# A change to a kernel

A Trainium2 kernel in raw Bass. Each change is traced through the code before it is run; then its result is given, and at the end why.

## The inputs

From the reference program:

~~~python
D_MODEL = 1024
BATCH = 1
SEQ = 256
DEPTH = 2
LRU_WIDTH = D_MODEL // 2
LRU_HEADS = 8
LRU_HEAD_DIM = LRU_WIDTH // LRU_HEADS
CONV_WIDTH = 4
LRU_C = 8.0
RWKV_WIDTH = D_MODEL // 2
RWKV_HEAD_DIM = 64
RWKV_HEADS = RWKV_WIDTH // RWKV_HEAD_DIM
DECAY_LORA = 64
AAA_LORA = 64
GATE_LORA = 128
RWKV_IN = 3 * RWKV_WIDTH + DECAY_LORA + AAA_LORA + GATE_LORA
EVEN_IN = 2 * LRU_WIDTH + RWKV_IN
GN_EPS = 64e-5
DIFF_HEAD_DIM = 64
DIFF_HEADS = D_MODEL // (2 * DIFF_HEAD_DIM)
DIFF_V_DIM = 2 * DIFF_HEAD_DIM
QKV_DIM = 2 * DIFF_HEADS * 2 * DIFF_HEAD_DIM + DIFF_HEADS * DIFF_V_DIM
ROPE_DIM = DIFF_HEAD_DIM // 4
ROPE_THETA = 500000.0
Q_BLOCK = 128
FFN_DIM = 2816
N_EXPERTS = 8
TOP_K = 2
EXPERT_DIM = 3584
RMS_EPS = 1e-6
F32 = jnp.float32
HEAD_DIM = 64
H_MLA = 8
H_MOBA = 8
MLA_WIDTH = H_MLA * HEAD_DIM
MOBA_WIDTH = H_MOBA * HEAD_DIM
D_MIX = MLA_WIDTH + MOBA_WIDTH
Q_LORA = 256
KV_LORA = 128
NOPE_DIM = 64
ROPE_DIM_2 = 32
V_DIM = HEAD_DIM
QK_DIM = NOPE_DIM + ROPE_DIM_2
def setup_inputs(seed=0):
    out = dict(first_inputs(seed))
    for name, value in second_inputs(seed + 1).items():
        if name != "x":
            out[name + "_2"] = value
    return out
def setup_inputs(seed=0):
    import zlib
    import numpy as np
    out = dict(_drawn_inputs(seed))
    spreads = {}
    factors = {'e_gate_a_b': 8.0,
     'e_gate_x_b': 8.0,
     'e_k_k': 5.003,
     'e_k_a': 2.867,
     'e_gn_w': 3.784,
     'e_gn_b': 3.861,
     'o_k_norm': 3.204,
     'o_lambda_q1': 2.719,
     'o_subln': 4.035,
     'norm_g_2': 8.0,
     'b_ada_2': 8.0,
     'mla_q_norm_g_2': 8.0,
     'mla_w_uq_2': 2.847,
     'mla_kv_norm_g_2': 8.0,
     'mla_q_g_2': 8.0,
     'mla_k_g_2': 8.0,
     'moba_q_g_2': 8.0,
     'moba_k_g_2': 8.0,
     'rel_bias_2': 4.944}
    for name, (base, spread) in spreads.items():
        noise = np.random.default_rng([zlib.crc32(name.encode()), seed]).standard_normal(out[name].shape)
        drawn = base * np.exp(spread * noise) if base else spread * noise
        out[name] = __import__('jax').numpy.asarray(drawn.astype(out[name].dtype))
    for name, factor in factors.items():
        out[name] = (out[name] * factor).astype(out[name].dtype)
    return out
~~~

## The kernel

This version passes the check below. Parts that the changes do not touch are left out, as marked.

~~~python
import math
from contextlib import ExitStack
import numpy as np
import concourse.bass as bass
from concourse import mybir
F32 = mybir.dt.float32
F32R = mybir.dt.float32r
I32 = mybir.dt.int32
U32 = mybir.dt.uint32
ALU = mybir.AluOpType
ACT = mybir.ActivationFunctionType
AX = mybir.AxisListType.X
P = 128
T = 256
TT = T // P
D = 1024
KD = D // P
BANK = 512
W = 512
NC4 = W // P
HALF = 64
# ... lines 22 to 25 left out
NE = 8
EF = 3584
E_CHUNKS = [1024, 1024, 1024, 512]
# ... lines 29 to 56 left out
    same = (j // HALF) == (t // HALF)
# ... lines 58 to 70 left out
        join = (j // (2 * s) == t // (2 * s)) & (j % (2 * s) >= s) & (t % (2 * s) < s)
# ... lines 72 to 82 left out
    at, where = 0, {}
# ... lines 84 to 88 left out
BIAS_ROW = 384
# ... lines 90 to 106 left out
        self.bank = []
        self.index = {}
    def add(self, name, who, bank=None):
        self.index[name] = len(self.by)
        self.bank.append(len(self.by) % 8 if bank is None else bank)
        self.by.append(who)
    def emptied_before(self, i):
        earlier = [j for j in range(i) if self.bank[j] == self.bank[i]]
# ... lines 115 to 118 left out
    def filled(self, name):
        return self.index[name] + 1
FFN_CHUNKS = [(0, FFN % BANK)] + [(FFN % BANK + c * BANK, BANK) for c in range(FFN // BANK)]
LEVELS = (2, 4, 8, 16, 32)
# ... lines 123 to 127 left out
def make_plan():
    plan = Plan()
    add = plan.add
# ... lines 131 to 138 left out
    for c in W_IN_ORDER:
# ... lines 140 to 144 left out
        elif c == W_IN_ORDER[3]:
            add("key_sum", "a")
            for u in range(2):
                add(("gate_g", u), "a")
            for u in range(2):
                add(("key_norm", u), "v")
# ... lines 151 to 188 stand in the diff
        add(("w_out", 0, m), "v", 2 + m)
    add(("w_out", 1, 0), "v", 4)
    norm("ffn", 0)
    add(("w_out", 1, 1), "v", 5)
    norm("ffn", 1)
    last = len(FFN_CHUNKS) - 1
# ... lines 195 to 314 left out
PLAN = make_plan()
# ... lines 316 to 318 left out
        self.index = {}
# ... lines 320 to 323 left out
        self.before = []
# ... lines 325 to 329 left out
        pair = self.ring[self.turn % len(self.ring)]
# ... lines 331 to 335 left out
    def add(self, name, dims, src, fill, split=True):
        self.index[name] = len(self.rows)
        self.rows.append((name, dims, src, fill if not split else None))
        if split:
            self.place_next()
            self.split.append(name)
            if fill is None:
                self.firsts += 1
            self.used[name] = ("fill", fill) if fill is not None else ("half", self.firsts)
# ... lines 345 to 418 left out
ZQ = HEAD0 + 512
ZV = ZQ + 1024
# ... lines 421 to 424 left out
    def __call__(self, instruction, to=None):
        sem = self.own if to is None else to
# ... lines 427 to 429 left out
    def twice(self, instruction, sem):
        self.made[sem.num] = self.made.get(sem.num, 0) + 2
        instruction.then_inc(sem, 2)
        self.eng.wait_ge(sem, self.made[sem.num])
# ... lines 434 to 436 left out
def build(nc, I, consts, buckets, out):
# ... lines 438 to 440 left out
    with ctx:
        def sb(name, shape, dt=F32):
            return ctx.enter_context(nc.sbuf_tensor(name, shape, dt))
        def sem(name):
            return ctx.enter_context(nc.semaphore(name))
        X = sb("X", [P, TT, D])
        xn_base = -(-nc.sbuf_base // 32) * 32
        XN = sb("XN", [P, TT, D])
        xt_base = -(-nc.sbuf_base // 32) * 32
        XT = sb("XT", [P, KD, T])
        YT = sb("YT", [P, KD, T])
# ... lines 452 to 462 left out
        bank = ctx.enter_context(nc.psum_tensor("bank", [P, 8 * BANK], F32))
        banks = [bank[:, i * BANK:(i + 1) * BANK] for i in range(8)]
        def R(at, n):
            assert at + n <= 25930
            return BIG[:, 12288 + at:12288 + at + n]
        def cst(name):
            at, n = WHERE[name]
            return CST[:, at:at + n]
        def prm(name, i=0):
            at = PARAM_AT[name] + i
            return PRM[:, at:at + 1]
# ... lines 474 to 479 left out
        filled = sem("bank_filled")
# ... lines 481 to 486 left out
        x_high = sem("x_high_ready")
# ... lines 488 to 511 left out
        lru_done = sem("lru_done")
# ... lines 513 to 523 left out
        decay_arg = sem("lru_decay_arg_ready")
        decay_ready = sem("lru_decay_ready")
        root_arg = sem("lru_root_arg_ready")
        root_ready = sem("lru_root_ready")
        shifted = sem("shifted_ready")
# ... lines 529 to 531 left out
        exps_ready = sem("decay_exps_ready")
        key_squares = sem("key_squares_ready")
        key_roots = sem("key_inverse_norms_ready")
# ... lines 535 to 540 stand in the diff
        gn_var = sem("group_variance_ready")
        gn_root = sem("group_root_ready")
        yT_ready = sem("mixer_result_ready")
# ... lines 544 to 583 left out
        def fill(pe, name):
            i = PLAN.index[name]
            before = PLAN.emptied_before(i)
            if before is not None:
                pe.wait_ge(emptied[before[0]], before[1])
            return banks[PLAN.bank[i]]
        def take(eng, name):
            eng.wait_ge(filled, PLAN.filled(name))
            return banks[PLAN.bank[PLAN.index[name]]]
        def wait_taken(eng, name):
            i = PLAN.index[name]
            who = PLAN.by[i]
            eng.wait_ge(emptied[who], sum(w == who for w in PLAN.by[:i + 1]))
# ... lines 597 to 601 left out
        def wait_used(eng, name):
            how, what = halves.used[name]
            if how == "fill":
                eng.wait_ge(filled, PLAN.filled(what))
# ... lines 606 to 612 left out
        def at_head(tt, h):
            return tt * 8 + h % 2 * 4 + h // 2
        def v3(ap, n):
            return ap.rearrange("p (a b) -> p a b", a=n)
        PS = v3(R(0, CT_RW * T), CT_RW)
        GG = v3(R(3584, 1024), 4)
        BON = v3(R(4608, 1024), 4)
        KB = v3(R(5632, 1024), 4)
        KT = v3(R(6656, 1024), 4)
        QR = R(7680, 2048).rearrange("p (c w t) -> p c w t", c=4, w=2)
        TMK = v3(R(9728, 1024), TT)
        TMT = v3(R(10752, 1024), TT)
        TMV = v3(R(11776, 1024), TT)
# ... lines 626 to 634 left out
        TWX = R(23600, 256)
# ... lines 636 to 638 left out
        LX = v3(YT[:, :, :].rearrange("p a b -> p (a b)")[:, 0:4 * (T + CONV - 1)], 4)
        XC, LG = BIAS[:, 0:4, :], BIAS[:, 4:8, :]
        GA, GX = XT[:, 0:4, :], XT[:, 4:8, :]
        T1, T2 = v3(R(17920, 1024), 4), v3(XN[:, 1, :], 4)
        B1T = v3(R(12800, 1024), 16)
        CB2 = v3(R(14848, 2048), 16)
# ... lines 645 to 659 stand in the diff
        SIL = v3(R(18432, 1024), 2)
        HH = v3(R(19456, 1024), 2)
        E_SIL = v3(R(18432, 1024), 2)
# ... lines 663 to 666 left out
        def split_part(name, at, n, base=big_base):
# ... lines 668 to 681 left out
        XTH = v3(split_part("x_high", 0, 2048, xn_base), KD)
# ... lines 683 to 727 left out
        s_pl = small(16).rearrange("p (c k) -> p c k", c=4)
        s_mean = small(16)
        s_var = small(16)
# ... lines 731 to 742 left out
        s_relb = small(8)
# ... lines 744 to 818 left out
        def e_tile_used(eng, it, q):
# ... lines 820 to 824 left out
            else:
                eng.wait_ge(m_first, it * N_INNER + E_INNER.index((kind, c, j)) + 1)
        def e_load(sp, expert, q):
# ... lines 828 to 836 left out
            sp.dma_start(dst, src).then_inc(m_loaded[q % E_SLOTS], 16)
# ... lines 838 to 844 left out
        def expert_loads(sp):
            sp.wait_ge(low_ready, halves.split.index(("w_o", 1, 1)) + 1)
            for q in range(RAW):
                e_load(sp, 0, q)
            sp.wait_ge(filled, PLAN.filled(("w_o", 1, 1)))
# ... lines 850 to 864 left out
        def bc(a, axis, shape):
            return a.unsqueeze(axis).broadcast_to(shape)
        @block.sync
        def _(sp):
            sp.dma_start(X[:, :, :], I["x"][0].rearrange("(m p) d -> p m d", p=P)).then_inc(x_loaded, 16)
            sp.dma_start(CST[:, 0:P], consts[:, 0:P]).then_inc(ident_loaded, 16)
            for i, (name, dims, src, fill_after) in enumerate(halves.rows):
# ... lines 872 to 876 left out
                elif i >= RAW:
                    before = halves.rows[i - RAW]
                    if before[3] is not None:
                        sp.wait_ge(filled, PLAN.filled(before[3]))
                    else:
                        sp.wait_ge(low_ready, halves.split.index(before[0]) + 1)
                at = i % RAW * HALF_TILE
                dst = BIG[:, at:at + dims[0] * dims[1]].rearrange("p (k n) -> p k n", k=dims[0])
                sp.dma_start(dst, src).then_inc(raw_loaded[i % RAW], 16)
# ... lines 886 to 891 left out
        def _(pool):
# ... lines 893 to 914 left out
            for dst, src in loads:
                pool.dma_start(dst, src, allow_slow_non_contiguous=True).then_inc(small_loaded, 16)
# ... lines 917 to 921 left out
            for dst, name in ((GAW, "e_gate_a_w"), (GXW, "e_gate_x_w")):
                src = I[name][0].rearrange("(c h) i j -> h i c j", h=2)
# ... lines 924 to 929 stand in the diff
            pool.wait_ge(bias_saved, 16)
            pool.wait_ge(lru_done, 1)
            pool.dma_start(BIAS[:, :, :], bass.AP(scratch.tensor, 127, [[BIAS_ROW - 1, P], [P * BIAS_ROW, NE], [1, T]]))\
                .then_inc(bias_loaded, 16)
            inverse_root(1)
            def modulation_weights(first, end):
                for q in range(first, end):
# ... lines 937 to 939 left out
                    for h in range(2):
                        l, n0 = divmod(i * ADA_W + h * 1024, 3 * D)
                        src = I["w_ada_2"][l][k * P:(k + 1) * P, n0:n0 + 1024]
                        pool.dma_start(ADAW[q % ADA_SLOTS][:, h * 1024:(h + 1) * 1024], src)\
                            .then_inc(ada_loaded[q % ADA_SLOTS], 16)
            pool.wait_ge(filled, PLAN.filled(("Up", 0, 1)))
# ... lines 946 to 958 left out
        def _(pe):
            mm = nc.tensor.matmul
# ... lines 961 to 990 left out
            def by_token(name, tile, n, ready=None, between=None):
# ... lines 992 to 1046 left out
            def lru_gates():
                pe.wait_ge(lru_w_loaded, 16 * 4)
                pe.wait_ge(conv_ready, 1)
                for u in range(4):
                    w = (GAW, GXW)[u // 2]
                    b = fill(pe, ("lru_gate", u))
                    for j in range(2):
                        c = 2 * (u % 2) + j
                        last = mm(b[:, j * T:(j + 1) * T], w[:, c, :], XC[:, c, :], start=True, stop=True)
                    last.then_inc(filled, 1)
# ... lines 1057 to 1102 left out
            def rows_by_token(units):
                for u in units:
                    src = (KB, KT, PS[:, 8:12, :])[u // 2]
                    b = fill(pe, ("by_token", u))
                    for c in range(4):
                        last = nc.tensor.transpose(b[:, c * P:(c + 1) * P],
                                                   src[:, c, (u % 2) * P:(u % 2 + 1) * P], IDENT)
                    last.then_inc(filled, 1)
# ... lines 1111 to 1128 left out
            def head_blocks(name, tt, lhs, rhs, n):
                b = [fill(pe, (name, tt, q)) for q in range(2)]
                for c in range(4):
                    for q in range(2):
                        for k in range(2):
                            r, t = slice(HALF * q, HALF * q + HALF), slice(tt * P + HALF * k, tt * P + HALF * k + HALF)
                            last = mm(b[q][HALF * k:HALF * k + HALF, c * n:(c + 1) * n], lhs(r, c, t), rhs(r, c, t),
# ... lines 1136 to 1165 stand in the diff
                            for r in chunks:
# ... lines 1167 to 1174 stand in the diff
                    for h in range(8):
                        for r in chunks:
# ... lines 1177 to 1223 stand in the diff
                    w_out_banks[c] = [fill(pe, ("w_out", c, m)) for m in range(TT)]
                high, low = split_half(pe, ("w_out", c, j))
                for m in range(TT):
                    if m and between is not None:
                        between()
                    t = slice(m * P, (m + 1) * P)
                    for k in range(4):
                        x = 4 * j + k
                        signal = (filled if j else first_half_used if m else None) if k == 3 else None
                        three_passes(w_out_banks[c][m], XTH[:, x, t], high[:, k, :], XTL[:, x, t], low[:, k, :],
# ... lines 1234 to 1636 left out
        def _(v):
# ... lines 1638 to 1641 left out
            MUL, ADD, SUB = ALU.mult, ALU.add, ALU.subtract
# ... lines 1643 to 1651 left out
            def low(n=1):
                for g in range(lows[0], min(lows[0] + n, len(halves.split))):
                    whole = raw(v, halves.split[g])
                    n_ = whole.shape[1]
                    v.wait_ge(high_ready, g + 1)
                    high_at, low_at = halves.pairs[g]
                    V(tt_(WM[low_at][:, 0:n_], whole, WM[high_at][:, 0:n_].bitcast(F32), SUB), low_ready)
                    lows[0] = g + 1
# ... lines 1660 to 1753 left out
            def token_shift(c):
# ... lines 1755 to 1763 left out
                v.sem_inc(shifted, 1)
# ... lines 1765 to 1820 left out
            def lru_decay():
                wait_taken(v, ("lru_gate", 3))
                for c in range(4):
                    V(ts(T1[:, c, :], GA[:, c, :], s_l[5][:, c:c + 1], None, MUL), decay_arg if c == 3 else None)
            def lru_root_argument():
                v.wait_ge(decay_ready, 1)
                V(stt(T2, T1, 1.0, T2, ADD, MUL), root_arg)
            def lru_input():
                v.wait_ge(root_ready, 1)
                V(tt_(T2, T2, GX, MUL))
            def lru_scan(cs):
# ... lines 1832 to 1882 stand in the diff
                V(tt_(XTL[:, c:c + 4, :], YT[:, c:c + 4, :], XTH[:, c:c + 4, :].bitcast(F32), SUB), y_low)
            def parities(a):
                return a.rearrange("p (c q t) -> p q c t", q=2, t=HALF)
            def group_mean(m):
                wait_taken(v, ("O", 2 * m + 1, 1))
                V(tt_(OO[:, m, :], OO[:, m, :], OVAL[:, m, :], ADD))
                V(d.reduce_sum(s_mean[:, 8 * m:8 * m + 8], v3(OO[:, m, :], 8), AX))
                V(ts(s_mean[:, 8 * m:8 * m + 8], s_mean[:, 8 * m:8 * m + 8], 1.0 / 64, None, MUL))
            def group_centred(m):
                heads = v3(OO[:, m, :], 8)
                V(tt_(heads, heads, bc(s_mean[:, 8 * m:8 * m + 8], 2, [P, 8, 64]), SUB))
                V(tt_(GSQ[:, m, :], OO[:, m, :], OO[:, m, :], MUL))
            def group_variance(m):
                var = s_var[:, 8 * m:8 * m + 8]
                V(d.reduce_sum(var, v3(GSQ[:, m, :], 8), AX))
                V(ts(var, var, 1.0 / 64, 64e-5, MUL, ADD), gn_var)
            def group_scaled(m):
                var, heads = s_var[:, 8 * m:8 * m + 8], v3(OO[:, m, :], 8)
                v.wait_ge(gn_root, m + 1)
                V(d.reciprocal(var, var))
                V(tt_(heads, heads, bc(var, 2, [P, 8, 64]), MUL), gn_ready)
            def group_out(m):
                t = slice(m * P, (m + 1) * P)
                b = take(v, ("OT", m))
                v.wait_ge(bonus_shifted, 4)
                for c in range(4):
# ... lines 1909 to 1949 stand in the diff
            add_row(("w_out",), 0, 0)
            add_row(("w_out",), 0, 1)
            low()
            add_row(("w_out",), 1, 0)
            x_out(("ffn", "xT"), lambda i: prm("e_ln_ffn", i), units=(0, 1))
            add_row(("w_out",), 1, 1)
            low()
            x_out(("ffn", "xT"), lambda i: prm("e_ln_ffn", i), units=(2, 3))
# ... lines 1958 to 1976 left out
            def hidden_low(c):
                kt = FFN_CHUNKS[c][1] // P
                for m in range(TT):
                    b = take(v, ("hT", c, m))[:, 0:kt * P].rearrange("p (k s) -> p k s", s=P)
                    x_lows[0] += 1
                    v.wait_ge(x_high, x_lows[0])
# ... lines 1983 to 2392 left out
                def values_out(u):
                    at = 512 * (u < 4) + 2 * (u % 4) * 64
                    b = take(v, ("pair", l, "values", u))[:, 0:260].rearrange("p (m c w) -> p m c w", m=TT, c=2)
                    rcb = s_rcb4[:, u % 2]
                    V(d.reciprocal(rcb, b[:, :, :, 0]))
                    V(tt_(O2[:, :, at:at + P].rearrange("p m (c w) -> p m c w", c=2), b[:, :, :, 1:65],
                          bc(rcb, 3, [P, TT, 2, 64]), MUL), ev)
# ... lines 2400 to 2458 left out
        def _(act):
# ... lines 2460 to 2491 left out
            def root(n, ready, to, a):
                act.wait_ge(ready, n)
                A(f(a, a, ACT.Sqrt), to)
# ... lines 2495 to 2510 left out
            def sigmoids(name, to, biases):
                for u in range(4):
                    b = take(act, (name, u))
                    for j in range(2):
                        c = 2 * (u % 2) + j
                        A(f(to[u // 2][:, c, :], b[:, j * T:(j + 1) * T], ACT.Sigmoid, bias=prm(biases[u // 2], c)),
                          ea if j else None)
            def token_rows(u):
                A(f((TMK, TMT, TMV)[u // 2][:, u % 2, :], take(act, ("by_token", u)), ACT.Copy), ea)
# ... lines 2520 to 2528 left out
            act.wait_ge(shifted, 1)
# ... lines 2530 to 2542 left out
            act.wait_ge(shifted, 2)
# ... lines 2544 to 2547 left out
            A(f(s_kn, take(act, "key_sum")[:, 0:16], ACT.Sqrt), ea)
            for u in range(2):
                b = take(act, ("gate_g", u)).rearrange("p (c t) -> p c t", c=2)
                A(f(GG[:, 2 * u:2 * u + 2, :], b, ACT.Copy), ea)
            high()
            high()
            unshifted(4)
            high()
            for u in (2, 3):
# ... lines 2557 to 2602 stand in the diff
            high()
            act.wait_ge(y_low, 2)
            high()
            x_out(("ffn", "xT"), lambda i: prm("e_ln_ffn", i), units=(0, 1))
# ... lines 2607 to 2664 left out
            def exponentials(u):
                act.wait_ge(maxima, u + 1)
                if u >= 2:
                    act.wait_ge(filled, PLAN.filled(("diff", "weightsT", u - 2, 1)))
                for c in range(2):
                    for m in range(TT):
                        at0, w = (2 * (u % 2) + c) * BANK + m * P, (m + 1) * P
                        q = 32 * (u // 4) + 8 * m + 2 * (u % 4) + c
                        A(f(EE[:, u % 2, c, m * P:m * P + w], bank[:, at0:at0 + w], ACT.Exp,
                            bias=s_nm3[:, u % 2, c, m:m + 1], scale=s_qk[:, q:q + 1]),
                          exps if (c, m) == (1, 1) else None)
                act.sem_inc(emptied["e"], 2)
            def weights_out(u):
                for c in range(2):
                    b = take(act, ("diff", "weightsT", u, c))[:, 0:3 * P].rearrange("p (k q) -> p k q", k=3)
                    if u >= 2 and c == 0:
                        act.wait_ge(filled, PLAN.filled(("diff", "values", u - 2, 1)))
                    A(f(PT[:, u % 2, c], b, ACT.Copy), ea)
            def head_out_squares(u):
                wait_taken(act, ("diff", "values", u, 1))
# ... lines 2685 to 2904 left out
    twice = [np.asarray(inputs[n])[l] for l in range(DEPTH2) for n in ("moba_q_g_2", "moba_k_g_2")]
# ... lines 2906 to 2935 left out
~~~

## The check

Each version is built for the chip and then run in the instruction-level simulator with its race detector on. The run must end, and the outputs must be finite and agree with the reference within bounds. A version can fail by a data race, a semaphore race, a deadlock, NaN or inf, wrong values, a read of memory that it has not written, or a refusal by the build. The simulator fills memory that was never written with NaN and refuses most reads of bytes that still belong to an earlier tile.

## Change 1, to the kernel above

~~~diff
--- before.py
+++ after.py
@@ -151,38 +151,79 @@
         elif c == W_IN_ORDER[4]:
             for u in range(2):
                 add(("bonus", u), "v")
-    for tt in range(TT):
-        for at, name in enumerate(("AB", "CB")):
-            for q in range(2):
-                add((name, tt, q), "v", 4 * tt + 2 * at + q)
-    for tt in range(TT):
+    def inverse_use(n, tt):
+        a = 4 * tt + (2 if n % 2 != tt else 0)
+        for g in range(2):
+            add(("U", n, 2 * tt + g), "a", a + g)
+    def inverse_steps(n, tt):
+        a, b = (4 * tt + (2 if (n % 2 != tt) == flip else 0) for flip in (True, False))
+        for g, at in enumerate((b, a)):
+            add(("dY", n, 2 * tt + g), "v", at)
+            if n < len(LEVELS) - 1:
+                add(("dX", n, 2 * tt + g), "v", at + 1)
+    def pair(name, tt, at):
         for q in range(2):
-            add(("A", tt, q), "v", 2 * tt + q)
+            add((name, tt, q), "v", at + q)
+    def by_token(u, at):
+        add(("by_token", u), "a", at)
+    def values(tt, z, o):
+        add(("ZV", tt), "a", z)
+        add(("OV", tt), "a", o)
+    pair("AB", 0, 0)
+    pair("A", 0, 2)
     for u in range(4):
-        add(("lru_gate", u), "a")
-    for u in (4, 5, 0, 1, 2, 3):
-        add(("by_token", u), "a")
-    for s in LEVELS:
-        for g in range(4):
-            add(("U", s, g), "a")
-        for g in range(4):
-            add(("dY", s, g), "v")
-            if s < LEVELS[-1]:
-                add(("dX", s, g), "v")
-    add("bias", "a", 5)
-    add(("ZV", 0), "a", 6)
-    add(("OV", 0), "a", 7)
-    for c in range(4):
-        for q in range(2 if c else 0):
+        add(("lru_gate", u), "a", u)
+    inverse_use(0, 0)
+    inverse_steps(0, 0)
+    pair("AB", 1, 4)
+    inverse_use(1, 0)
+    inverse_steps(1, 0)
+    pair("A", 1, 6)
+    inverse_use(2, 0)
+    by_token(4, 6)
+    by_token(0, 7)
+    inverse_steps(2, 0)
+    pair("CB", 0, 4)
+    inverse_use(3, 0)
+    inverse_use(0, 1)
+    by_token(2, 4)
+    inverse_steps(3, 0)
+    inverse_steps(0, 1)
+    inverse_use(4, 0)
+    inverse_use(1, 1)
+    inverse_steps(4, 0)
+    values(0, 0, 1)
+    pair("CB", 1, 2)
+    inverse_steps(1, 1)
+    inverse_use(2, 1)
+    add(("SA", 0), "v", 2)
+    inverse_steps(2, 1)
+    add(("dS", 0), "v", 3)
+    for q in range(2):
+        add(("O", 0, q), "a", q)
+    inverse_use(3, 1)
+    by_token(5, 2)
+    for q in range(2):
+        add(("Z", 1, q), "v", q)
+    inverse_steps(3, 1)
+    add(("SA", 1), "v", 2)
+    inverse_use(4, 1)
+    add(("dS", 1), "v", 3)
+    by_token(1, 2)
+    inverse_steps(4, 1)
+    for q in range(2):
+        add(("O", 1, q), "a", q)
+    by_token(3, 3)
+    add("bias", "a", 2)
+    values(1, 7, 5)
+    for c in (2, 3):
+        for q in range(2):
             add(("Z", c, q), "v", q)
         add(("SA", c), "v", 2)
-        if c == 0:
-            add(("ZV", 1), "a", 0)
-            add(("OV", 1), "a", 1)
         if c < 3:
             add(("dS", c), "v", 3)
         for q in range(2):
-            add(("O", c, q), "a", 4 + 2 * (c % 2) + q)
+            add(("O", c, q), "a", 2 * c + q)
     for m in range(TT):
         add(("OT", m), "v", m)
     for m in range(TT):
@@ -535,6 +576,8 @@
         shift_scaled = sem("unshifted_part_ready")
         chunk_ops = sem("chunk_operands_ready")
         inverse_in = sem("inverse_operands_ready")
+        lower_ready = sem("lower_blocks_ready")
+        joins_ready = sem("level_operands_ready")
         state_ready = sem("state_ready")
         gn_ready = sem("group_norm_ready")
         bonus_shifted = sem("bonus_with_norm_shift_ready")
@@ -645,15 +688,15 @@
         AL = v3(R(18944, 1024), 16)
         YI = v3(R(20992, 1024), 16)
         XI = v3(YT[:, 0:4, :].rearrange("p a b -> p (a b)"), 16)
-        AM = v3(R(0, 1024), 16)
+        AM = [v3(R(at, 1024), 16) for at in (0, 13824)]
         UU = v3(XN[:, 0, :], 16)
-        ST = [v3(R(2048, 256), 4), v3(R(5632, 256), 4)]
+        ST = [v3(R(2048, 256), 4), v3(R(22320, 256), 4)]
         ZS = R(2560, 512)
         ZVAL, OVAL = v3(R(0, 1024), TT), v3(R(1024, 1024), TT)
         SAN = R(3072, 512)
-        OO = v3(R(6656, 1024), TT)
+        OO = v3(R(19968, 1024), TT)
         GSQ = v3(R(9728, 1024), TT)
-        DS = v3(R(6144, 256), 4)
+        DS = v3(R(22064, 256), 4)
         ROWB = R(23040, BIAS_ROW)
         BUCK = R(25500, BIAS_ROW)
         ROWS = R(3968, 2 * P)
@@ -924,6 +967,16 @@
                 for h in range(2):
                     pool.dma_start(dst[64 * h:64 * h + 64, :, 64 * h:64 * h + 64], src[h])\
                         .then_inc(lru_w_loaded, 16)
+            def level_operands(tt):
+                q = slice(8 * tt, 8 * tt + 8)
+                pool.wait_ge(lower_ready, tt + 1)
+                for n, s in enumerate(LEVELS):
+                    if n > 1:
+                        pool.wait_ge(filled, PLAN.filled(("U", n - 2, 2 * tt + 1)))
+                    g.tensor_tensor(out=AM[n % 2][:, q, :], in0=AL[:, q, :], op=ALU.mult,
+                                    in1=bc(cst(f"join{s}"), 1, [P, 8, HALF])).then_inc(joins_ready, 1)
+            level_operands(0)
+            level_operands(1)
             wait_taken(pool, "bias")
             rows = scratch.rearrange("h (q i) -> h q i", q=P)
             pool.dma_start(rows, ROWB[0:NE, :].unsqueeze(1).broadcast_to([NE, P, BIAS_ROW])).then_inc(bias_saved, 16)
@@ -1136,30 +1189,35 @@
                                       start=True, stop=True)
                         if c == 3:
                             last.then_inc(filled, 1)
-            for tt in range(TT):
-                for name, src in (("AB", KB), ("CB", KT)):
+            def key_products(name, tt):
+                src = KT if name == "CB" else KB
+                if name == "A":
+                    head_blocks("A", tt, lambda r, c, t: QR[r, c, 0, t], lambda r, c, t: KB[r, c, t], HALF)
+                else:
                     head_blocks(name, tt, lambda r, c, t: src[r, c, t], lambda r, c, t: QR[r, c, :, t], P)
-            for tt in range(TT):
-                head_blocks("A", tt, lambda r, c, t: QR[r, c, 0, t], lambda r, c, t: KB[r, c, t], HALF)
-            lru_gates()
-            pe.wait_ge(shifted, 4)
-            rows_by_token((4, 5, 0, 1, 2, 3))
             chunks = [slice(0, HALF), slice(HALF, P)]
-            for n, s in enumerate(LEVELS):
-                for gr in range(4):
-                    pe.wait_ge(inverse_in, 4 * n + gr + 1)
-                    b = fill(pe, ("U", s, gr))
+            def inverse_use(n, tt):
+                pe.wait_ge(joins_ready, len(LEVELS) * tt + n + 1)
+                for gr in (2 * tt, 2 * tt + 1):
+                    if n:
+                        wait_taken(pe, ("dY", n - 1, gr))
+                    else:
+                        pe.wait_ge(inverse_in, tt + 1)
+                    b = fill(pe, ("U", n, gr))
                     for i in range(4):
                         for r in chunks:
-                            last = mm(b[r, i * HALF:(i + 1) * HALF], AM[r, 4 * gr + i, :], YI[r, 4 * gr + i, :],
-                                      start=True, stop=True)
+                            last = mm(b[r, i * HALF:(i + 1) * HALF], AM[n % 2][r, 4 * gr + i, :],
+                                      YI[r, 4 * gr + i, :], start=True, stop=True)
                     last.then_inc(filled, 1)
-                for gr in range(4):
-                    wait_taken(pe, ("U", s, gr))
+            def inverse_steps(n, tt):
+                for gr in (2 * tt, 2 * tt + 1):
+                    wait_taken(pe, ("U", n, gr))
+                    if n:
+                        wait_taken(pe, ("dX", n - 1, gr))
                     for name in ("dY", "dX"):
-                        if name == "dX" and s == LEVELS[-1]:
+                        if name == "dX" and n == len(LEVELS) - 1:
                             continue
-                        b = fill(pe, (name, s, gr))
+                        b = fill(pe, (name, n, gr))
                         for i in range(4):
                             k = 4 * gr + i
                             lhs, rhs = (XI, UU) if name == "dY" else (UU, XI)
@@ -1167,8 +1225,6 @@
                                 last = mm(b[r, i * HALF:(i + 1) * HALF], lhs[r, k, :], rhs[r, k, :],
                                           start=True, stop=True)
                         last.then_inc(filled, 1)
-            b = fill(pe, "bias")
-            mm(b[0:NE, 0:BIAS_ROW], s_relb[0:32, :], BUCK[0:32, :], start=True, stop=True).then_inc(filled, 1)
             def from_values(tt):
                 for name, w in (("ZV", 0), ("OV", 1)):
                     b = fill(pe, (name, tt))
@@ -1177,47 +1233,105 @@
                             last = mm(b[r, h * 64:(h + 1) * 64], CB2[r, at_head(tt, h), w * HALF:(w + 1) * HALF],
                                       TMV[r, tt, h * 64:(h + 1) * 64], start=True, stop=True)
                     last.then_inc(filled, 1)
-            from_values(0)
-            wait_taken(pe, ("dY", LEVELS[-1], 3))
-            for c in range(4):
+            heads = [(h // 2, h % 2, chunks[h % 2], slice(h * HALF, (h + 1) * HALF)) for h in range(8)]
+            out = {}
+            def from_state(c, b, w, start, stop):
+                r, t0 = chunks[c % 2], slice(c * HALF, (c + 1) * HALF)
+                for p, q, ch, at in heads:
+                    last = mm(b[q][r, p * HALF:(p + 1) * HALF], QR[ch, p, w, t0], ST[c % 2][ch, p, :],
+                              start=start and p == 0, stop=stop and p == 3, skip_group_check=True)
+                    if stop and p == 3:
+                        last.then_inc(filled, 1)
+            def state_values(c):
+                pe.wait_ge(state_ready, c)
+                from_state(c, [fill(pe, ("Z", c, q)) for q in range(2)], 0, True, True)
+            def state_outputs(c):
+                out[c] = [fill(pe, ("O", c, q)) for q in range(2)]
+                if c:
+                    from_state(c, out[c], 1, True, False)
+            def corrections(c):
                 tt, r = c // 2, chunks[c % 2]
-                t0 = slice(c * HALF, (c + 1) * HALF)
-                heads = [(h // 2, h % 2, chunks[h % 2], slice(h * HALF, (h + 1) * HALF)) for h in range(8)]
-                def from_state(b, w, start, stop):
-                    for p, q, ch, at in heads:
-                        last = mm(b[q][r, p * HALF:(p + 1) * HALF], QR[ch, p, w, t0], ST[c % 2][ch, p, :],
-                                  start=start and p == 0, stop=stop and p == 3, skip_group_check=True)
-                        if stop and p == 3:
-                            last.then_inc(filled, 1)
-                out = [fill(pe, ("O", c, q)) for q in range(2)]
-                if c:
-                    pe.wait_ge(state_ready, c)
-                    from_state([fill(pe, ("Z", c, q)) for q in range(2)], 0, True, True)
-                    from_state(out, 1, True, False)
-                    wait_taken(pe, ("Z", c, 1))
-                else:
-                    wait_taken(pe, ("ZV", 0))
+                wait_taken(pe, ("Z", c, 1) if c else ("ZV", 0))
                 z = ZS if c else ZVAL[:, 0, :]
                 b = fill(pe, ("SA", c))
                 for h, (p, q, ch, at) in enumerate(heads):
                     last = mm(b[r, at], YI[r, at_head(tt, h), :], z[r, at], start=h == 0, stop=h == 7,
                               skip_group_check=True)
                 last.then_inc(filled, 1)
-                if c == 0:
-                    from_values(1)
+            def state_change(c):
+                tt, r = c // 2, chunks[c % 2]
                 wait_taken(pe, ("SA", c))
-                if c < 3:
-                    b = fill(pe, ("dS", c))
-                    for p, q, ch, at in heads:
-                        to = b[ch, p * HALF:(p + 1) * HALF]
-                        mm(to, TMK[r, tt, at], SAN[r, at], start=True, stop=False, skip_group_check=True)
-                        last = mm(to, TMT[r, tt, at], TMV[r, tt, at], start=False, stop=True, skip_group_check=True)
-                    last.then_inc(filled, 1)
+                b = fill(pe, ("dS", c))
+                for p, q, ch, at in heads:
+                    to = b[ch, p * HALF:(p + 1) * HALF]
+                    mm(to, TMK[r, tt, at], SAN[r, at], start=True, stop=False, skip_group_check=True)
+                    last = mm(to, TMT[r, tt, at], TMV[r, tt, at], start=False, stop=True, skip_group_check=True)
+                last.then_inc(filled, 1)
+            def outputs(c):
+                tt, r = c // 2, chunks[c % 2]
                 for h, (p, q, ch, at) in enumerate(heads):
-                    last = mm(out[q][r, p * HALF:(p + 1) * HALF], B1T[r, at_head(tt, h), :], SAN[r, at],
+                    last = mm(out[c][q][r, p * HALF:(p + 1) * HALF], B1T[r, at_head(tt, h), :], SAN[r, at],
                               start=c == 0 and p == 0, stop=p == 3, skip_group_check=True)
                     if p == 3:
                         last.then_inc(filled, 1)
+            last_level = len(LEVELS) - 1
+            key_products("AB", 0)
+            key_products("A", 0)
+            lru_gates()
+            inverse_use(0, 0)
+            inverse_steps(0, 0)
+            key_products("AB", 1)
+            inverse_use(1, 0)
+            inverse_steps(1, 0)
+            key_products("A", 1)
+            inverse_use(2, 0)
+            pe.wait_ge(shifted, 4)
+            rows_by_token((4, 0))
+            inverse_steps(2, 0)
+            key_products("CB", 0)
+            inverse_use(3, 0)
+            inverse_use(0, 1)
+            rows_by_token((2,))
+            inverse_steps(3, 0)
+            inverse_steps(0, 1)
+            inverse_use(4, 0)
+            inverse_use(1, 1)
+            inverse_steps(4, 0)
+            from_values(0)
+            key_products("CB", 1)
+            inverse_steps(1, 1)
+            inverse_use(2, 1)
+            wait_taken(pe, ("dY", last_level, 1))
+            corrections(0)
+            inverse_steps(2, 1)
+            state_change(0)
+            state_outputs(0)
+            outputs(0)
+            inverse_use(3, 1)
+            rows_by_token((5,))
+            state_values(1)
+            inverse_steps(3, 1)
+            corrections(1)
+            state_outputs(1)
+            inverse_use(4, 1)
+            state_change(1)
+            rows_by_token((1,))
+            inverse_steps(4, 1)
+            outputs(1)
+            rows_by_token((3,))
+            b = fill(pe, "bias")
+            mm(b[0:NE, 0:BIAS_ROW], s_relb[0:32, :], BUCK[0:32, :], start=True, stop=True).then_inc(filled, 1)
+            from_values(1)
+            wait_taken(pe, ("dY", last_level, 3))
+            for c in (2, 3):
+                state_values(c)
+                state_outputs(c)
+                corrections(c)
+                if c < 3:
+                    state_change(c)
+                else:
+                    wait_taken(pe, ("SA", c))
+                outputs(c)
             w_out_banks = {}
             def w_out_half(c, j, between=None):
                 if j == 0:
@@ -1832,51 +1946,86 @@
                 for c in cs:
                     V(d.tensor_tensor_scan(T1[:, c, :], GA[:, c, :], T2[:, c, :], 0.0, MUL, ADD))
             def lru_gated():
-                v.wait_ge(filled, PLAN.filled(("dY", LEVELS[-1], 3)))
+                v.wait_ge(filled, PLAN.filled(("dY", len(LEVELS) - 1, 3)))
                 V(tt_(YT[:, 0:4, :], T1, LG, MUL), lru_done)
             pair = CST[:, WHERE["before_chunk"][0]:WHERE["before_chunk"][0] + P]
             def blocks_of(tt):
                 return slice(8 * tt, 8 * tt + 8)
-            for tt in range(TT):
-                take(v, ("AB", tt, 1))
-                x = bank[:, 4 * tt * BANK:(4 * tt + 2) * BANK].rearrange("p (i w t) -> p i w t", w=2, t=HALF)
+            def pair_at(name, tt):
+                take(v, (name, tt, 1))
+                at = PLAN.bank[PLAN.index[(name, tt, 0)]] * BANK
+                return bank[:, at:at + 2 * BANK]
+            def products_with_b(tt):
+                x = pair_at("AB", tt).rearrange("p (i w t) -> p i w t", w=2, t=HALF)
                 V(tt_(YI[:, blocks_of(tt), :], x[:, :, 0, :], bc(cst("join1_up"), 1, [P, 8, HALF]), MUL))
                 V.twice(tt_(B1T[:, blocks_of(tt), :], x[:, :, 1, :], bc(cst("until_chunk"), 1, [P, 8, HALF]), MUL), ev)
-                take(v, ("CB", tt, 1))
-                x = bank[:, (4 * tt + 2) * BANK:(4 * tt + 4) * BANK].rearrange("p (i x) -> p i x", x=P)
+            def products_with_k(tt):
+                x = pair_at("CB", tt).rearrange("p (i x) -> p i x", x=P)
                 V.twice(tt_(CB2[:, blocks_of(tt), :], x, bc(pair, 1, [P, 8, P]), MUL), ev)
-            def join(s, gr):
-                q = slice(4 * gr, 4 * gr + 4)
-                V(tt_(AM[:, q, :], AL[:, q, :], bc(cst(f"join{s}"), 1, [P, 4, HALF]), MUL), inverse_in)
-            for tt in range(TT):
+            def inverse_start(tt):
                 q = blocks_of(tt)
-                take(v, ("A", tt, 1))
-                x = bank[:, 2 * tt * BANK:(2 * tt + 2) * BANK].rearrange("p (q x) -> p q x", q=2)[:, :, 0:4 * HALF]
+                x = pair_at("A", tt).rearrange("p (q x) -> p q x", q=2)[:, :, 0:4 * HALF]
                 after = cst("after_chunk").unsqueeze(1).unsqueeze(1).broadcast_to([P, 2, 4, HALF])
                 V.twice(tt_(AL[:, q, :].rearrange("p (q c) t -> p q c t", q=2),
                             x.rearrange("p q (c t) -> p q c t", c=4), after, MUL), ev)
+                v.sem_inc(lower_ready, 1)
                 V(tt_(XI[:, q, :], AL[:, q, :], bc(cst("join1"), 1, [P, 8, HALF]), MUL))
                 V(tt_(XI[:, q, :], bc(cst("ident_chunk"), 1, [P, 8, HALF]), XI[:, q, :], SUB))
-                V(tt_(YI[:, q, :], bc(cst("ident_chunk"), 1, [P, 8, HALF]), YI[:, q, :], SUB))
-                join(LEVELS[0], 2 * tt)
-                join(LEVELS[0], 2 * tt + 1)
+                V(tt_(YI[:, q, :], bc(cst("ident_chunk"), 1, [P, 8, HALF]), YI[:, q, :], SUB), inverse_in)
+            def inverse_steps(n, tt):
+                for gr in (2 * tt, 2 * tt + 1):
+                    q = slice(4 * gr, 4 * gr + 4)
+                    b = v3(take(v, ("dY", n, gr))[:, 0:4 * HALF], 4)
+                    V(tt_(YI[:, q, :], YI[:, q, :], b, SUB), ev)
+                    if n < len(LEVELS) - 1:
+                        b = v3(take(v, ("dX", n, gr))[:, 0:4 * HALF], 4)
+                        V(tt_(XI[:, q, :], XI[:, q, :], b, SUB), ev)
+            def rows_of(c):
+                return slice(64 * (c % 2), 64 * (c % 2) + 64)
+            def parities(a):
+                return a.rearrange("p (c q t) -> p q c t", q=2, t=HALF)
+            def values_summed(c):
+                r = rows_of(c)
+                take(v, ("Z", c, 1))
+                wait_taken(v, ("ZV", c // 2))
+                by_parity = bank[r, 0:2 * BANK].rearrange("p (q x) -> p q x", q=2)[:, :, 0:4 * HALF]
+                V.twice(tt_(parities(ZS[r, :]), by_parity.rearrange("p q (c t) -> p q c t", c=4),
+                            parities(ZVAL[r, c // 2, :]), ADD), ev)
+            def corrections_out(c):
+                r = rows_of(c)
+                V(ts(SAN[r, :], take(v, ("SA", c))[r, :], -1.0, None, MUL), ev)
+            def next_state(c):
+                b = v3(take(v, ("dS", c))[:, 0:4 * HALF], 4)
+                if c:
+                    V(tt_(DS, b, ST[c % 2], ADD), ev)
+                else:
+                    V(d.tensor_copy(DS, b), ev)
+                V(tt_(ST[(c + 1) % 2], DS, bc(s_pl[:, :, c], 2, [P, 4, HALF]), MUL), state_ready)
+            products_with_b(0)
+            inverse_start(0)
+            inverse_steps(0, 0)
+            products_with_b(1)
+            inverse_steps(1, 0)
+            inverse_start(1)
+            inverse_steps(2, 0)
+            products_with_k(0)
+            inverse_steps(3, 0)
+            inverse_steps(0, 1)
+            inverse_steps(4, 0)
+            products_with_k(1)
+            inverse_steps(1, 1)
             lru_decay()
+            corrections_out(0)
+            inverse_steps(2, 1)
+            next_state(0)
             V(tt_(GX, GX, XC, MUL))
-            for n, s in enumerate(LEVELS):
-                for gr in range(4):
-                    q = slice(4 * gr, 4 * gr + 4)
-                    b = v3(take(v, ("dY", s, gr))[:, 0:4 * HALF], 4)
-                    V(tt_(YI[:, q, :], YI[:, q, :], b, SUB), ev)
-                    if s < LEVELS[-1]:
-                        b = v3(take(v, ("dX", s, gr))[:, 0:4 * HALF], 4)
-                        V(tt_(XI[:, q, :], XI[:, q, :], b, SUB), ev)
-                        join(LEVELS[n + 1], gr)
-                if n == 1:
-                    lru_root_argument()
-                elif n == 2:
-                    lru_input()
-                elif n == 3:
-                    lru_scan((0, 1))
+            values_summed(1)
+            inverse_steps(3, 1)
+            corrections_out(1)
+            lru_root_argument()
+            next_state(1)
+            inverse_steps(4, 1)
+            low()
             def y_lows(c):
                 x_lows[0] += 1
                 v.wait_ge(x_high, x_lows[0])
@@ -1909,41 +2058,27 @@
                     V(stt(YT[:, 4 + c, t], b[:, c * P:(c + 1) * P], prm("e_gn_w", c), BON[:, c, t], MUL, ADD),
                       ev if c == 3 else None)
                 V(tt_(YT[:, 4:8, t], YT[:, 4:8, t], GG[:, :, t], MUL), yT_ready if m else None)
-            lru_scan((2, 3))
+            values_summed(2)
+            lru_input()
+            corrections_out(2)
+            lru_scan((0,))
+            next_state(2)
+            lru_scan((1, 2))
+            values_summed(3)
+            lru_scan((3,))
+            corrections_out(3)
             lru_gated()
-            for c in range(4):
-                r = slice(64 * (c % 2), 64 * (c % 2) + 64)
-                if c:
-                    take(v, ("Z", c, 1))
-                    wait_taken(v, ("ZV", c // 2))
-                    by_parity = bank[r, 0:2 * BANK].rearrange("p (q x) -> p q x", q=2)[:, :, 0:4 * HALF]
-                    V.twice(tt_(parities(ZS[r, :]), by_parity.rearrange("p q (c t) -> p q c t", c=4),
-                                parities(ZVAL[r, c // 2, :]), ADD), ev)
-                if c == 2:
-                    group_mean(0)
-                V(ts(SAN[r, :], take(v, ("SA", c))[r, :], -1.0, None, MUL), ev)
-                if c == 2:
-                    group_centred(0)
-                elif c == 3:
-                    group_variance(0)
-                if c < 3:
-                    b = v3(take(v, ("dS", c))[:, 0:4 * HALF], 4)
-                    if c:
-                        V(tt_(DS, b, ST[c % 2], ADD), ev)
-                    else:
-                        V(d.tensor_copy(DS, b), ev)
-                    V(tt_(ST[(c + 1) % 2], DS, bc(s_pl[:, :, c], 2, [P, 4, HALF]), MUL), state_ready)
-                if c < 2:
-                    low()
+            low()
             y_lows(0)
+            for m in range(TT):
+                group_mean(m)
+                group_centred(m)
+                group_variance(m)
             group_scaled(0)
+            group_scaled(1)
+            group_out(0)
+            group_out(1)
             lambda_difference()
-            group_mean(1)
-            group_centred(1)
-            group_variance(1)
-            group_out(0)
-            group_scaled(1)
-            group_out(1)
             low()
             y_lows(4)
             low()
@@ -2557,46 +2692,61 @@
                 b = take(act, ("w_in", u)).rearrange("p (c t) -> p c t", c=2)
                 A(f(LG[:, 2 * u - 4:2 * u - 2, :], b, ACT.Gelu_apprx_tanh), ea)
             high()
+            sigmoids("lru_gate", (GA, GX), ("e_gate_a_b", "e_gate_x_b"))
+            def inverse_uses(n, tt):
+                for gr in (2 * tt, 2 * tt + 1):
+                    b = v3(take(act, ("U", n, gr))[:, 0:4 * HALF], 4)
+                    A(f(UU[:, 4 * gr:4 * gr + 4, :], b, ACT.Copy), ea)
+            def values_out(tt):
+                A(f(ZVAL[:, tt, :], take(act, ("ZV", tt)), ACT.Copy), ea)
+                A(f(OVAL[:, tt, :], take(act, ("OV", tt)), ACT.Copy), ea)
+            def outputs_out(c):
+                r = slice(64 * (c % 2), 64 * (c % 2) + 64)
+                take(act, ("O", c, 1))
+                at = PLAN.bank[PLAN.index[("O", c, 0)]] * BANK
+                by_parity = bank[r, at:at + 2 * BANK].rearrange("p (q x) -> p q x", q=2)[:, :, 0:4 * HALF]
+                A.twice(f(OO[r, c // 2, :].rearrange("p (c q t) -> p q c t", q=2, t=HALF),
+                          by_parity.rearrange("p q (c t) -> p q c t", c=4), ACT.Copy), ea)
+            inverse_uses(0, 0)
+            inverse_uses(1, 0)
+            inverse_uses(2, 0)
+            token_rows(4)
+            token_rows(0)
+            inverse_uses(3, 0)
+            inverse_uses(0, 1)
+            token_rows(2)
+            inverse_uses(4, 0)
+            inverse_uses(1, 1)
+            values_out(0)
+            inverse_uses(2, 1)
+            act.wait_ge(decay_arg, 1)
+            A(f(T2, T1, ACT.Tanh))
+            outputs_out(0)
+            inverse_uses(3, 1)
+            token_rows(5)
+            A(f(GA, T1, ACT.Exp, scale=-1.0))
+            A(f(T1, T1, ACT.Exp, scale=-2.0), decay_ready)
+            inverse_uses(4, 1)
+            token_rows(1)
+            outputs_out(1)
+            token_rows(3)
+            A(f(ROWB[0:NE, :], take(act, "bias")[0:NE, 0:BIAS_ROW], ACT.Copy), ea)
+            values_out(1)
+            root(1, root_arg, root_ready, T2)
+            outputs_out(2)
+            wait_taken(act, ("bonus", 1))
+            for c in range(4):
+                A(f(BON[:, c, :], BON[:, c, :], ACT.Identity, bias=prm("e_gn_b", c)), bonus_shifted)
+            outputs_out(3)
+            act.wait_ge(lru_done, 1)
+            A(f(XTH[:, 0:4, :], YT[:, 0:4, :], ACT.Copy), x_high)
+            root(1, gn_var, gn_root, s_var[:, 0:8])
+            root(2, gn_var, gn_root, s_var[:, 8:16])
             A(f(s_cc, PRM[:, PARAM_AT["c_2"]:PARAM_AT["c_2"] + KD], ACT.Silu), c_silu)
             act.wait_ge(lam_dots, 1)
             A(f(s_lam[:, 0:2], s_lam[:, 0:2], ACT.Exp), lam_exps)
             act.wait_ge(angles, 1)
             A(f(s_ang, s_ang, ACT.Sin), sines)
-            sigmoids("lru_gate", (GA, GX), ("e_gate_a_b", "e_gate_x_b"))
-            for u in (4, 5, 0, 1, 2, 3):
-                token_rows(u)
-            for n, s in enumerate(LEVELS):
-                for gr in range(4):
-                    b = v3(take(act, ("U", s, gr))[:, 0:4 * HALF], 4)
-                    A(f(UU[:, 4 * gr:4 * gr + 4, :], b, ACT.Copy), ea)
-                if n == 0:
-                    act.wait_ge(decay_arg, 1)
-                    A(f(T2, T1, ACT.Tanh))
-                    A(f(GA, T1, ACT.Exp, scale=-1.0))
-                    A(f(T1, T1, ACT.Exp, scale=-2.0), decay_ready)
-                elif n == 2:
-                    root(1, root_arg, root_ready, T2)
-                elif n == 3:
-                    wait_taken(act, ("bonus", 1))
-                    for c in range(4):
-                        A(f(BON[:, c, :], BON[:, c, :], ACT.Identity, bias=prm("e_gn_b", c)), bonus_shifted)
-            A(f(ROWB[0:NE, :], take(act, "bias")[0:NE, 0:BIAS_ROW], ACT.Copy), ea)
-            for tt in range(TT):
-                A(f(ZVAL[:, tt, :], take(act, ("ZV", tt)), ACT.Copy), ea)
-                A(f(OVAL[:, tt, :], take(act, ("OV", tt)), ACT.Copy), ea)
-            for c in range(4):
-                r = slice(64 * (c % 2), 64 * (c % 2) + 64)
-                if c == 3:
-                    root(1, gn_var, gn_root, s_var[:, 0:8])
-                take(act, ("O", c, 1))
-                at = (4 + 2 * (c % 2)) * BANK
-                by_parity = bank[r, at:at + 2 * BANK].rearrange("p (q x) -> p q x", q=2)[:, :, 0:4 * HALF]
-                A.twice(f(OO[r, c // 2, :].rearrange("p (c q t) -> p q c t", q=2, t=HALF),
-                          by_parity.rearrange("p q (c t) -> p q c t", c=4), ACT.Copy), ea)
-                if c == 1:
-                    act.wait_ge(lru_done, 1)
-                    A(f(XTH[:, 0:4, :], YT[:, 0:4, :], ACT.Copy), x_high)
-            root(2, gn_var, gn_root, s_var[:, 8:16])
             high()
             act.wait_ge(yT_ready, 1)
             A(f(XTH[:, 4:8, :], YT[:, 4:8, :], ACT.Copy), x_high)
~~~

### Trace

1. Hunks in order.
 - Plan: a new interleaved order of AB, A, CB, lru_gate, by_token, U, dY, dX, ZV, OV, SA, dS, Z, O, with explicit banks.
 - Semaphores: `lower_ready` and `joins_ready` are new.
 - Buffers: `AM` becomes two buffers at 0 and 13824, `ST[1]` moves to 22320, `OO` to 19968, `DS` to 22064.
 - Pool: `level_operands(0)`, `level_operands(1)`.
 - PE, V: chunk recurrence interleaved with the inverse; LRU and group norm moved.
 - ACT: same interleave; silu, lambda exp and sine moved to the end.

2. Does the plan's order equal each consumer's order, since `emptied` is a count?
 - The "a" entries run gates, U00, U10, U20, by4, by0, U30, U01, by2, U40, U11, ZV0, OV0, U21, O0, U31, by5, U41, by1, O1, by3, bias, ZV1, OV1, O2, O3.
 - ACT's calls run `sigmoids`, the three uses, rows 4, 0, uses, row 2, uses, `values_out(0)`, U21, `outputs_out(0)`, U31, 5, U41, 1, `outputs_out(1)`, 3, bias, `values_out(1)`, 2, 3. They are identical.
 - The "v" entries run AB0, A0, st00, AB1, st10, A1, st20, CB0, st30, st01, st40, CB1, st11, SA0, st21, dS0, Z1, st31, SA1, dS1, st41, Z2, SA2, dS2, Z3, SA3. V's calls match one by one.

3. Does `filled` rise in plan order? PE's list matches, except that `state_outputs(1)` fills the O1 banks before U41, dS1, by1 and st41. It passes `stop=False`, so it increments nothing. `outputs(1)` increments after st41, where O1 stands in the plan. The early fill waits on the last user of banks 0 and 1, which is Z1; st31 and st41 use banks 4 to 7. Nothing enters banks 0 or 1 while O1 is open: dS1 has 3 and by1 has 2. For c = 2 and 3, O takes 4,5 and 6,7 while Z, SA and dS take 0 to 3.

4. Bank arithmetic. For tt=0, n=0: U in 0,1; a=0, b=2, so g0 has dY 2, dX 3 and g1 has 0, 1. For tt=1, n=4: U in 6,7; dY in 4 and 6. ZV1 in 7 follows U(4,3); OV1 in 5 follows dX(3,3). `values_summed` reads banks 0 and 1, the Z banks. `pair_at` and `outputs_out` look their base up in the plan. The old and new lists both hold 56 U, dY and dX entries, and the other groups keep their counts, so later automatic banks do not move.

5. Pool and AM. AL is finished by `V.twice`, which waits, and then `v.sem_inc(lower_ready, 1)` follows. Pool writes n=0 and n=1 without a reuse wait; n=2 waits for U(0, 2tt+1), n=4 for U(2, 2tt+1), and both groups of a tile are then read. The tt=1 blocks are separate columns. PE waits `joins_ready` 1..5 for tt=0 and 6..10 for tt=1. Pool reaches 6 only after 5, which needs U20; PE issues U20 before U01, so no cycle forms. Both inputs and the output are SBUF, legal for GPSIMD. The constants come after V's own use of the constant tile; the line that loads the join columns is left out.

6. Are YI, XI and UU ordered? U(0) waits `inverse_in` tt+1, given after the last of XI and YI. Later U(n,gr) waits dY(n-1,gr) taken, and steps wait U taken and dX(n-1,gr) taken. V rewrites YI only after dY(n,gr) is filled, behind U(n,gr) on PE; the Trainium skill's tensor engine page states that matmuls complete in program order. ACT rewrites UU at n+1 after PE's steps at n. All three orders hold.

7. Aliases in R.
 - PS spans 0..3584 and by_token 5 reads PS[8:12], 2048..3072. ZS (2560) is first written after Z1, and Z1 is behind by5 on PE. ST[0] (2048) is written after dS1, later still.
 - AM[0] blocks 0..7 share 0..512 with `ZVAL[:, 0, :]`; ACT writes that after ZV0, behind U40. Blocks 8..15 give way to `ZVAL[:, 1, :]` after U41.
 - KB and KT stay live until by1 and by3, and the old OO, DS and ST[1] lay on them; all three moved away. New spans: OO 19968..20992, between AL's end and YI's start; DS 22064..22320; ST[1] 22320..22576, below ROWB at 23040; AM[1] 13824..14848, between B1T and CB2. No printed live buffer overlaps. Other occupants stand in left-out lines.
 - GSQ covers TMK. It is written after `corrections_out(3)`, whose SA3 is behind dS2, the last TMK reader.

8. Are token rows ready for the state? dS0 reads TMK, TMT, TMV tile 0, from by0, by2, by4, all before U40 on ACT, whose taking PE has awaited. ZV0's fill waits dY(4,1) taken, which follows CB0 on V. dS2 reads by1, by3, by5; its bank 3 was last by3, so its fill waits for that. `from_values(1)` comes after CB1 and by5 were taken.

9. State buffers. `next_state(0)` writes ST[1], with `state_ready` 1 awaited by Z1. `next_state(1)` reads ST[1], writes ST[0], giving 2. `next_state(2)` rewrites ST[1] after dS2, behind PE's reads for c=1. SAN rows alternate by c%2; SA2 is behind `outputs(0)` and SA3 behind `outputs(1)`.

10. Deadlock through the LRU. ACT waits `decay_arg` after U21; V gives it in `lru_decay` before SA0. V waits `decay_ready` after SA1; ACT gives it after row 5. ACT waits `root_arg` after `values_out(1)`; V gave it before dS1. V waits `root_ready` after Z2 was taken; Z2 needs only O1 taken and `state_ready` 2. ACT reaches `outputs_out(3)` after V's `corrections_out(3)`; then V's `lru_gated` gives `lru_done`, ACT copies XTH, and V's `y_lows(0)` passes. Both roots wait on group variances that V issues before `group_scaled(0)`. No loop appears.

11. XI and YT. `lru_gated` waits for dY(4,3) filled before overwriting XI; UU gives way to XTH only after that. `low()` is called twice before `y_lows(0)`, as before, so split indices keep their pairing.

12. Moved `lam_exps`, `sines` and `c_silu`: V uses lambda in `lambda_difference`, now after `group_out(1)`. Consumers of the sines and of `c_silu` are in left-out lines; the printed lines show none that blocks ACT beforehand.

13. Weighing. No fault follows from the printed lines. The riskiest new access is Pool's rewrite of `AM[n % 2]` under PE's reads, closed by `pool.wait_ge(filled, PLAN.filled(("U", n - 2, 2 * tt + 1)))`. What remains is an unseen occupant of the moved regions, or an unseen early waiter on the moved activations. The forecast is that the version passes.

Verdict before the run: it passes the check (chance of passing: 80 in 100).

### Result

The version passed the check. It also gave the right result on a Trainium2 chip.

## Why change 1 passed

A near version failed with a data race:

~~~text
PsumBankConflict: PSUM bank conflict (core 0): PE WRITE(bank) and the earlier PE WRITE(bank) both use PSUM bank 0, partitions 64-95, and nothing orders them: the earlier instruction is PE instruction #1233 and engine PE is only synchronized with PE instructions through #1194. PSUM collision: two Tensor Engine matmuls from different row tiles (stationary operands at SBUF partitions 0 and 64, tiling mode 64x64) write the same PSUM bank quadrant (partitions 64-127 and 64-127) without ordering. The PE array runs different row tiles of one tiling mode concurrently; on trn2 this is NRT error 1004 (PSUM_COLLISION) at 4 or more fp32 columns per matmul and silently wrong sums at 1-2 columns.
[cut]
~~~

From that version to this one:

~~~diff
--- before.py
+++ after.py
@@ -210,8 +210,8 @@
     inverse_use(4, 1)
     add(("dS", 1), "v", 3)
+    by_token(1, 2)
+    inverse_steps(4, 1)
     for q in range(2):
         add(("O", 1, q), "a", q)
-    by_token(1, 2)
-    inverse_steps(4, 1)
     by_token(3, 3)
     add("bias", "a", 2)
@@ -691,11 +691,11 @@
         AM = [v3(R(at, 1024), 16) for at in (0, 13824)]
         UU = v3(XN[:, 0, :], 16)
-        ST = [v3(R(2048, 256), 4), v3(R(5632, 256), 4)]
+        ST = [v3(R(2048, 256), 4), v3(R(22320, 256), 4)]
         ZS = R(2560, 512)
         ZVAL, OVAL = v3(R(0, 1024), TT), v3(R(1024, 1024), TT)
         SAN = R(3072, 512)
-        OO = v3(R(6656, 1024), TT)
+        OO = v3(R(19968, 1024), TT)
         GSQ = v3(R(9728, 1024), TT)
-        DS = v3(R(6144, 256), 4)
+        DS = v3(R(22064, 256), 4)
         ROWB = R(23040, BIAS_ROW)
         BUCK = R(25500, BIAS_ROW)
@@ -1313,10 +1313,10 @@
             inverse_steps(3, 1)
             corrections(1)
+            state_outputs(1)
             inverse_use(4, 1)
             state_change(1)
-            state_outputs(1)
-            outputs(1)
             rows_by_token((1,))
             inverse_steps(4, 1)
+            outputs(1)
             rows_by_token((3,))
             b = fill(pe, "bias")
@@ -2728,6 +2728,6 @@
             A(f(T1, T1, ACT.Exp, scale=-2.0), decay_ready)
             inverse_uses(4, 1)
+            token_rows(1)
             outputs_out(1)
-            token_rows(1)
             token_rows(3)
             A(f(ROWB[0:NE, :], take(act, "bias")[0:NE, 0:BIAS_ROW], ACT.Copy), ea)
~~~

The easiest place to break is the accumulation in the `("O", 1, q)` banks, 0 and 1. `from_state` writes bank `q` from `QR[ch, p, w, t0]`, so bank 0 takes row tile 0. `outputs(1)` then adds into both banks from `B1T[r, ...]` with `r` at partitions 64 to 127, so bank 0 also takes row tile 64.

The PSUM page and the message give the rule: two row tiles of one tiling mode may not write one bank quadrant unordered. Matmuls completing in program order does not satisfy it.

The near version called `state_outputs(1)` and `outputs(1)` back to back. No wait stands between the two sets of matmuls. `wait_taken(pe, ("SA", c))` and the bank waits in `fill` that follow it cover only work before the matmuls of `state_outputs(1)`. The message fits: bank 0, partitions 64-95, stationary operands at 0 and 64. That #1233 belongs to `from_state` is likely, since no call is named.

Here `state_outputs(1)` precedes `inverse_use(4, 1)`, and `outputs(1)` follows `inverse_steps(4, 1)`. In the latter, `wait_taken(pe, ("U", n, gr))` waits for ACT, which waited on a `filled` raised by a later PE matmul. That orders the pair. For c = 2 and 3 the SA wait does it, because `corrections(c)` follows `state_outputs(c)`.

A second protection is the move of `ST[1]`, `DS` and `OO` off KB and KT, which `rows_by_token((1,))` and `rows_by_token((3,))` still read. The old addresses with this order probably give wrong data or a race (not run).

The trace in hindsight. The pass was forecast without meeting the main risk. Step 3 found `state_outputs(1)` early and its banks untouched by others, but never asked about two row tiles in one O bank. The closing step names AM instead.

Step 3, "PE's list matches, except that `state_outputs(1)`": `state_outputs(2)` and `state_outputs(3)` also fill ahead of SA, and for c = 2 ahead of dS. Step 10, "Z2 needs only O1 taken and `state_ready` 2": PE must also pass `wait_taken(pe, ("dY", last_level, 3))` and the bank waits of the fills before it.

Step 7 soundly closed the KB and KT aliases. Steps 5, 7 and 12 rested partly on left-out lines: the constant load, other occupants, and the consumers of the sines and `c_silu`. The simulator pass settles those for its checks; the chip run gave the right result.

To carry over. When PE calls that accumulate into one PSUM bank are reordered, list the SBUF start partition of each stationary operand; where two row tiles of one tiling mode meet in one bank quadrant, find between them an explicit drain or a wait that follows from the increment of the first write or of a later PE matmul. Issue order on PE does not count as that wait.
